# A change to a kernel

A Trainium2 kernel in Tile for eight cores. Each change is traced through the code before it is run; then its result is given, and at the end why.

## The inputs

From the reference program:

~~~python
D_MODEL = 1024
BATCH = 1
SEQ = 2048
DEPTH = 1
CTX_LEN = 256
GRID_W = 64
EPS = 1e-6
NEG_INF = -1e30
GDN_HEADS = 4
GDN_DK = 128
GDN_DV = 128
GDN_QKV = GDN_HEADS * (2 * GDN_DK + GDN_DV)
GDN_WIDTH = GDN_HEADS * GDN_DV
SHORT_CONV = 5
CHUNK = 64
ATT_HEADS = 8
ATT_KV_HEADS = 2
ATT_GROUP = ATT_HEADS // ATT_KV_HEADS
ATT_HD = 64
ATT_WIDTH = ATT_HEADS * ATT_HD
ATT_KV_WIDTH = ATT_KV_HEADS * ATT_HD
WINDOW = 128
ATT_BLOCK = 128
ROPE_BASE = 10000.0
AXIS_DIM = ATT_HD // 2
STATE_SIZES = (GDN_QKV, 2 * GDN_HEADS, 2 * GDN_HEADS, ATT_KV_WIDTH, ATT_KV_WIDTH)
REST_SIZES = (GDN_WIDTH, ATT_WIDTH, ATT_WIDTH, D_MODEL, D_MODEL)
N_STATE = GDN_QKV + 4 * GDN_HEADS + 2 * ATT_KV_WIDTH
N_IN = N_STATE + GDN_WIDTH + 2 * ATT_WIDTH + 2 * D_MODEL
kernel_name = 'hybrid_gdn_swa_prefix_dit'
_drawn_inputs = setup_float32
def setup_float32(seed: int = 0) -> dict:
    key = jax.random.key(0)
    ks = jax.random.split(key, 18)
    f32 = jnp.float32
    def nrm(k, shape, s):
        return jax.random.normal(k, shape, f32) * s
    x = nrm(ks[0], (BATCH, SEQ, D_MODEL), 1.0)
    c = nrm(ks[1], (BATCH, D_MODEL), 1.0)
    ctx = nrm(ks[2], (BATCH, CTX_LEN, D_MODEL), 1.0)
    c_ctx = nrm(ks[3], (D_MODEL,), 1.0)
    norm_w = 1.0 + nrm(ks[4], (DEPTH, D_MODEL), 0.02)
    w_mod = nrm(ks[5], (DEPTH, D_MODEL, 3 * D_MODEL), 0.5 * D_MODEL ** -0.5)
    b_mod = nrm(ks[6], (DEPTH, 3 * D_MODEL), 0.01)
    w_in = nrm(ks[7], (DEPTH, D_MODEL, N_IN), D_MODEL ** -0.5)
    conv_w = nrm(ks[8], (DEPTH, SHORT_CONV, GDN_QKV), SHORT_CONV ** -0.5)
    a_log = jnp.log(jax.random.uniform(ks[9], (DEPTH, 2, GDN_HEADS), f32, 1.0, 16.0))
    dt = jnp.exp(jax.random.uniform(ks[10], (DEPTH, 2, GDN_HEADS), f32, math.log(1e-3), math.log(1e-1)))
    dt_bias = dt + jnp.log(-jnp.expm1(-dt))
    gdn_norm_w = 1.0 + nrm(ks[11], (DEPTH, GDN_DV), 0.02)
    q_norm_w = 1.0 + nrm(ks[12], (DEPTH, ATT_HD), 0.02)
    k_norm_w = 1.0 + nrm(ks[13], (DEPTH, ATT_HD), 0.02)
    sink = nrm(ks[14], (DEPTH, ATT_HEADS), 0.5)
    w_proj_a = nrm(ks[15], (DEPTH, GDN_WIDTH, D_MODEL), GDN_WIDTH ** -0.5)
    w_proj_b = nrm(ks[16], (DEPTH, ATT_WIDTH, D_MODEL), ATT_WIDTH ** -0.5)
    w_out = nrm(ks[17], (DEPTH, D_MODEL, D_MODEL), D_MODEL ** -0.5)
    return {'x': x, 'c': c, 'ctx': ctx, 'c_ctx': c_ctx, 'norm_w': norm_w, 'w_mod': w_mod,
            'b_mod': b_mod, 'w_in': w_in, 'conv_w': conv_w, 'a_log': a_log, 'dt_bias': dt_bias,
            'gdn_norm_w': gdn_norm_w, 'q_norm_w': q_norm_w, 'k_norm_w': k_norm_w, 'sink': sink,
            'w_proj_a': w_proj_a, 'w_proj_b': w_proj_b, 'w_out': w_out}
def setup_float32(seed=0):
    import zlib
    import numpy as np
    out = dict(_drawn_inputs(seed))
    spreads = {}
    factors = {'ctx': 7.737,
     'c_ctx': 3.769,
     'norm_w': 8.0,
     'b_mod': 8.0,
     'a_log': 3.843,
     'gdn_norm_w': 8.0,
     'q_norm_w': 8.0,
     'k_norm_w': 8.0,
     'sink': 8.0}
    for name, (base, spread) in spreads.items():
        noise = np.random.default_rng([zlib.crc32(name.encode()), seed]).standard_normal(out[name].shape)
        drawn = base * np.exp(spread * noise) if base else spread * noise
        out[name] = jnp.asarray(drawn.astype(out[name].dtype))
    for name, factor in factors.items():
        out[name] = (out[name] * factor).astype(out[name].dtype)
    return out
def setup_inputs():
    return {k: jnp.asarray(v).astype(jnp.bfloat16) for k, v in setup_float32(0).items()}
~~~

## The kernel

This version passes the check below. Parts that the changes do not touch are left out, as marked.

~~~python
import numpy as np
import ml_dtypes
from concourse import mybir
import concourse.bass as bass
from concourse.libnrt import PhysicalAddress, get_dma_mask_from_physical, logical_to_physical_core_id
F32 = mybir.dt.float32
BF = mybir.dt.bfloat16
FP = mybir.dt.float16
U16 = mybir.dt.uint16
ALU = mybir.AluOpType
ACT = mybir.ActivationFunctionType
AX = mybir.AxisListType
GROUPS = [list(range(8))]
NEG = -1.0e30
def input_shard_spec():
    mesh = ("core_a", "core_b", "hbm")
    return {"w_mod": (None, None, mesh), "b_mod": (None, mesh)}
def _tables():
    bf = ml_dtypes.bfloat16
    i = np.arange(128)
    r, c = i[:, None], i[None, :]
    t = {}
    ident = np.eye(128)
    rev = ident[::-1]
    perm = np.stack([ident if p < 4 else rev for p in range(8)]).astype(np.float16)
# ... lines 26 to 56 left out
    for p in range(8):
        for w in range(4):
            lt = p % 4 + 4 - 4 * (w % 2)
            tok = 128 * (lt if p < 4 else 15 - lt) + i
            for ax, pos in ((0, tok // 64), (1, tok % 64)):
# ... lines 62 to 66 left out
                rope[p, :, w, 1, o + 16:o + 32] = np.sin(ang)
    sv = np.zeros((8, 128, 2), np.float32)
    sv[4:, :, 0] = 1.0
    sv[:4, :, 1] = 1.0
    def raw16(a, lead):
        return np.ascontiguousarray(a).view(np.uint16).reshape(a.shape[:lead] + (-1,))
    id8 = np.broadcast_to(ident.astype(np.float16), (8, 128, 128))
    t["a"] = np.concatenate([raw16(perm, 2), raw16(id8, 2), raw16(sv, 2)], 2)
    t["b"] = np.concatenate([raw16(cb, 1), raw16(lvs, 1)], 1)
    t["p"] = np.concatenate([raw16(rope.astype(np.float32), 2), raw16(am, 2)], 2)
    return t
def kernel(tc, ins, outs):
    nc = tc.nc
    out = outs[0]
    tab = {k: nc.inline_tensor(v, name="tab_" + k) for k, v in _tables().items()}
    pid = nc.partition_id()
    s = pid // 4
    h = pid % 4
    x, w_in = ins["x"], ins["w_in"]
    from contextlib import ExitStack
    es = ExitStack()
    P1 = es.enter_context(tc.sbuf_pool(name="p1", bufs=1))
    PX = es.enter_context(tc.sbuf_pool(name="px", bufs=3))
    PS = es.enter_context(tc.psum_pool(name="ps", bufs=1))
    PR = es.enter_context(tc.sbuf_pool(name="pr", bufs=1))
    PY = es.enter_context(tc.sbuf_pool(name="py", bufs=1))
    def ps_a(shape, dt=F32):
        return PS.tile(shape, dt, tag="a", bufs=4, name="psa")
    def ps_b(shape, dt=F32):
        return PS.tile(shape, dt, tag="b", bufs=1, name="psb")
    def ps_d(shape, dt=F32):
        return PS.tile(shape, dt, tag="d", bufs=1, name="psd")
    def ps_s(shape, dt=F32):
        return PS.tile(shape, dt, tag="a", bufs=4, name="pss")
    V, A, T, G, S = nc.vector, nc.scalar, nc.tensor, nc.gpsimd, nc.sync
    cT = P1.tile([128, 2, 8], BF, name="cT")
    S.dma_start(out=cT[:, 0, :], in_=ins["c"][0, :].rearrange("(p k) -> p k", p=128))
    A.dma_start(out=cT[:, 1, :], in_=ins["c_ctx"].rearrange("(p k) -> p k", p=128))
    wmod = PR.tile([128, 8, 384], BF, name="wmod", offset=41792)
    S.dma_start(out=wmod[:], in_=ins["w_mod"][0].rearrange("(p k) n -> p k n", p=128))
    bmod = P1.tile([128, 3], BF, name="bmod")
    A.dma_start(out=bmod[:], in_=ins["b_mod"][0].rearrange("(m p) -> p m", p=128))
    nw = P1.tile([128, 8], BF, name="nw")
    A.dma_start(out=nw[:], in_=ins["norm_w"][0, :].rearrange("(k p) -> p k", p=128))
    ta = P1.tile([128, 260], U16, name="ta")
    S.dma_start(out=ta[:], in_=tab["a"][bass.ds(pid, 1)].rearrange("o p f -> p (o f)"))
    perm, ident = ta[:, 0:128].bitcast(FP), ta[:, 128:256].bitcast(FP)
    sv = ta[:, 256:260].bitcast(F32)
    xw2 = P1.tile([128, 2, 1024], BF, name="xw2")
    nx = [0]
    def load_x(src):
        t = PY.tile([128, 1024], FP, name="xt%d" % nx[0], offset=2048 * (nx[0] % 8))
        nx[0] += 1
        S.dma_start(out=t[:].bitcast(BF), in_=src)
        return t
    xts = {}
    for i in range(2):
        xts["c%d" % i] = load_x(ins["ctx"][0, bass.ds(128 * i + s * (128 - 256 * i), 128), :])
    for i in range(4):
        xts["l%d" % i] = load_x(x[0, bass.ds(128 * i + s * (1920 - 256 * i), 128), :])
    wi = w_in[0].rearrange("(k p) n -> p k n", p=128)
    wq = PR.tile([128, 8, 3, 128], BF, name="wq", offset=33600)
    for m in range(3):
        S.dma_start(out=wq[:, :, m, :], in_=wi[:, :, bass.ds(h * 128 + 512 * m, 128)])
    cw = P1.tile([128, 5, 3], BF, name="cw")
    for m in range(3):
        S.dma_start(out=cw[:, :, m:m + 1],
                    in_=ins["conv_w"][0, :, bass.ds(h * 128 + 512 * m, 128)].rearrange("t (p o) -> p t o", o=1))
    wbd = P1.tile([128, 8, 16], BF, name="wbd")
    S.dma_start(out=wbd[:], in_=wi[:, :, 1536:1552])
    for i in range(4, 6):
        xts["l%d" % i] = load_x(x[0, bass.ds(128 * i + s * (1920 - 256 * i), 128), :])
    tb = P1.tile([128, 1920], U16, name="tb")
    S.dma_start(out=tb[:], in_=tab["b"][:])
    cb = tb[:, 0:1024].bitcast(BF).rearrange("p (a b) -> p a b", a=8)
    Mgt, Mlt, Mle, Mge, ones, identb, NEG1, NEG2 = [cb[:, i, :] for i in range(8)]
    lv = tb[:, 1024:1920].bitcast(FP).rearrange("p (d l c) -> p d l c", d=2, l=7)
    ald = P1.tile([128, 2, 8], BF, name="ald")
    S.dma_start(out=ald[:, 0, :], in_=ins["a_log"].rearrange("o a b -> (o a b)").partition_broadcast(128))
    S.dma_start(out=ald[:, 1, :], in_=ins["dt_bias"].rearrange("o a b -> (o a b)").partition_broadcast(128))
    for j in range(2):
        lt = h + 4 - 4 * j
        S.dma_start(out=xw2[:, j, :], in_=x[0, bass.ds(128 * ((lt + s * (15 - 2 * lt)) % 16), 128), :])
    own = []
    for j in range(2):
        t = PY.tile([128, 1024], FP, name="xt%d" % nx[0], offset=2048 * (nx[0] % 8))
        nx[0] += 1
        own.append((xw2[:, j, :], t[:]))
    for i in range(6, 9):
        xts["l%d" % i] = load_x(x[0, bass.ds(128 * i + s * (1920 - 256 * i), 128), :])
    wza = PR.tile([128, 8, 128], BF, name="wza", offset=39744)
    S.dma_start(out=wza[:], in_=wi[:, :, bass.ds(h * 128 + 1808, 128)])
    gnw = P1.tile([128, 128], BF, name="gnw")
    S.dma_start(out=gnw[:], in_=ins["gdn_norm_w"][0, :].partition_broadcast(128))
    tp = P1.tile([128, 1536], U16, name="tp")
    S.dma_start(out=tp[:], in_=tab["p"][bass.ds(pid, 1)].rearrange("o p f -> p (o f)"))
    rope = tp[:, 0:1024].bitcast(F32).rearrange("p (w t e) -> p w t e", w=4, t=2)
    am = tp[:, 1024:1536].bitcast(BF).rearrange("p (j b c) -> p j b c", j=2, b=2)
    qkw = P1.tile([128, 2, 64], BF, name="qkw")
    S.dma_start(out=qkw[:, 0, :], in_=ins["q_norm_w"][0, :].partition_broadcast(128))
    S.dma_start(out=qkw[:, 1, :], in_=ins["k_norm_w"][0, :].partition_broadcast(128))
    snk = P1.tile([128, 8], BF, name="snk")
    S.dma_start(out=snk[:], in_=ins["sink"][0, :].partition_broadcast(128))
    silc = P1.tile([128, 2, 8], F32, name="silc")
    A.activation(silc[:], cT[:], ACT.Tanh, scale=0.5)
    silb = P1.tile([128, 2, 8], BF, name="silb")
    sil2 = P1.tile([128, 2, 8], F32, name="sil2")
    V.scalar_tensor_tensor(sil2[:], silc[:], 1.0, cT[:], ALU.add, ALU.mult)
    V.tensor_scalar(silb[:], sil2[:], 0.5, None, ALU.mult)
    pm = ps_a([128, 3, 2])
    for m in range(3):
        for k in range(8):
            T.matmul(pm[:, m, :], wmod[:, k, m * 128:(m + 1) * 128], silb[:, :, k], start=(k == 0), stop=(k == 7))
    mine = P1.tile([128, 6], F32, name="mine")
    V.tensor_tensor(mine[:].rearrange("p (m t) -> p m t", t=2), pm[:], bmod[:].unsqueeze(2).to_broadcast([128, 3, 2]), ALU.add)
    mods = P1.tile([128, 8, 6], F32, name="mods")
    with tc.collective(replica_groups=GROUPS, shared_outs=[mods[:]], sems=1) as cc:
        inc = cc.remote_dma_broadcast_einops(mods[:], mine[:], remote_sem=cc.sems[0], repeat="R p f -> S p R f")
        cc.wait_inc(cc.sems[0], inc, acquire=[mods[:]])
    mv = mods[:].rearrange("p r (m t) -> p (r m) t", t=2)
    ssq = P1.tile([128, 16], F32, name="ssq")
    rs = P1.tile([128, 16], F32, name="rs")
    mhalf = P1.tile([128, 16], F32, name="mhalf")
    G.memset(mhalf[:], -0.5)
    def rsqrt(dst, src, eps, e):
        G.tensor_scalar(dst, src, eps, None, ALU.add)
        G.tensor_tensor(dst, dst, e, ALU.pow)
    def norm_group(tiles, j0):
        n = len(tiles)
        for i, (src, dst) in enumerate(tiles):
            col = ssq[:, j0 + i:j0 + i + 1]
            junk = PX.tile([128, 1024], BF, name="junk", tag="w8", bufs=2)
            A.activation(junk[:], src, ACT.Square, scale=1.0 / 32.0, accum_out=col)
        rsqrt(rs[:, j0:j0 + n], ssq[:, j0:j0 + n], 1e-6, mhalf[:, 0:n])
        for i, (src, dst) in enumerate(tiles):
            V.tensor_scalar(dst, src, rs[:, j0 + i:j0 + i + 1], None, ALU.mult)
        return [dst for src, dst in tiles]
    def in_place(*names):
        return [(xts[nm][:].bitcast(BF), xts[nm][:]) for nm in names]
    def ps_c(shape, dt=F32):
        return PS.tile(shape, dt, tag="c", bufs=2, name="psq")
    hT = PR.tile([128, 8, 11, 128], FP, name="hT", offset=0)
    hN = P1.tile([128, 8, 2, 128], FP, name="hN")
    flip = [0]
    def evict_affine(dst, src, k, t):
        flip[0] ^= 1
        if flip[0]:
            A.activation(dst, src, ACT.Identity, scale=scl[:, k, t:t + 1], bias=mv[:, k, t:t + 1])
        else:
            V.tensor_scalar(dst, src, scl[:, k, t:t + 1], mv[:, k, t:t + 1], ALU.mult, ALU.add)
    def transposes(dst, tiles, lo, pmat, t, ps):
        n = len(tiles)
        for k in range(8):
            p = ps([128, n, 128], FP)
            for i in range(n):
                T.transpose(p[:, i, :], tiles[i][:, k * 128:(k + 1) * 128], pmat)
            evict_affine(dst[:, k, lo:lo + n, :], p[:], k, t)
    raw = PR.tile([128, 3, 1028], FP, name="raw", offset=22528)
    rawc = PR.tile([128, 2, 260], FP, name="rawc", offset=28704)
    G.memset(raw[:, :, 0:2], 0.0)
    G.memset(rawc[:, :, 0:2], 0.0)
    G.memset(rawc[:, :, 258:260], 0.0)
    def qkv_group(g, ps):
        for m in (1, 2, 0):
            p = ps([128, 512])
            for k in range(8):
                T.matmul(p[:], wq[:, k, m, :], hT[:, k, 2 + 4 * g:6 + 4 * g, :].rearrange("p a b -> p (a b)"),
                         start=(k == 0), stop=(k == 7))
            A.activation(raw[:, m, 2 + 512 * g:514 + 512 * g], p[:], ACT.Copy)
    dg = PR.tile([128, 5, 3, 128], FP, name="dg", offset=29760)
    def conv_weights():
        wsel = P1.tile([128, 5, 3], F32, name="wsel")
        wtmp = P1.tile([128, 5, 3], F32, name="wtmp")
        for tap in range(5):
            V.tensor_scalar(wtmp[:, tap, :], cw[:, 4 - tap, :], sv[:, 0:1], 0.5, ALU.mult, ALU.mult)
            V.tensor_scalar(wsel[:, tap, :], cw[:, tap, :], sv[:, 1:2], 0.5, ALU.mult, ALU.mult)
        V.tensor_tensor(wsel[:], wsel[:], wtmp[:], ALU.add)
        for tap in range(5):
            for m in range(3):
                V.tensor_scalar(dg[:, tap, m, :], ident, wsel[:, tap, m:m + 1], None, ALU.mult)
    z = P1.tile([128, 10, 3, 128], FP, name="z", tag="z")
    qk = z
    eps2 = P1.tile([128, 2, 5], F32, name="eps2")
    G.memset(eps2[:, 0, :], 128e-6)
    G.memset(eps2[:, 1, :], 1e-6)
    rn = P1.tile([128, 2, 10], F32, name="rn")
    def conv_chunk(c, ps):
        m0 = 1 if c < 2 else 0
        p = ps([128, 3, 128])
        for m in range(m0, 3):
            for tap in range(5):
                src = rawc[:, m - 1, c * 128 + tap:c * 128 + tap + 128] if c < 2 else \
                    raw[:, m, (c - 2) * 128 + tap:(c - 2) * 128 + tap + 128]
                T.matmul(p[:, m, :], src, dg[:, tap, m, :], start=(tap == 0), stop=(tap == 4))
        th = PX.tile([128, 3, 128], F32, name="th", tag="th2", bufs=1)
        A.activation(th[:, m0:3, :], p[:, m0:3, :], ACT.Tanh)
        V.scalar_tensor_tensor(z[:, c, m0:3, :], th[:, m0:3, :], 1.0, p[:, m0:3, :], ALU.add, ALU.mult)
    def l2(c0, c1, m0):
        n = c1 - c0
        for c in range(c0, c1):
            for m in range(m0, 2):
                sq = PX.tile([128, 128], BF, name="sq", bufs=1)
                A.activation(sq[:], z[:, c, m, :], ACT.Square, scale=1.0 if m else 128 ** 0.5, accum_out=rn[:, m, c:c + 1])
        r = rn[:, m0:2, c0:c1]
        G.tensor_tensor(r, r, eps2[:, m0:2, 0:n], ALU.add)
        G.tensor_tensor(r, r, mhalf[:, 0:n * (2 - m0)].rearrange("p (a b) -> p a b", b=n), ALU.pow)
        for m in range(m0, 2):
            V.tensor_tensor(qk[:, c0:c1, m, :], z[:, c0:c1, m, :], rn[:, m, c0:c1].unsqueeze(2).to_broadcast([128, n, 128]), ALU.mult)
    kqT = P1.tile([128, 10, 2, 128], FP, name="kqT", tag="kqT")
    def kq_transposes(c0, c1, m0, ps):
        n = c1 - c0
        p = ps([128, n, 2, 128], FP)
        for i in range(n):
            T.transpose(p[:, i, 0, :], qk[:, c0 + i, 1, :], ident)
            if m0 == 0:
                T.transpose(p[:, i, 1, :], qk[:, c0 + i, 0, :], ident)
        A.activation(kqT[:, c0:c1, 0:2 - m0, :], p[:, :, 0:2 - m0, :], ACT.Copy)
    bd = P1.tile([128, 10, 16], F32, name="bd")
    def bd_proj(c0, c1, ps):
        n = c1 - c0
        p = ps([128, n, 16])
        for i in range(n):
            for k in range(8):
                T.matmul(p[:, i, :], hT[:, k, c0 + i, :], wbd[:, k, :], start=(k == 0), stop=(k == 7))
        V.tensor_copy(bd[:, c0:c1, :], p[:])
    beta8 = P1.tile([128, 10, 8], F32, name="beta8")
    ea = P1.tile([128, 8], F32, name="ea")
    dec = P1.tile([128, 10, 8], F32, name="dec")
    sp = P1.tile([128, 10, 8], F32, name="sp")
    spb = P1.tile([128, 10, 8], F32, name="spb")
    g8 = P1.tile([128, 10, 8], F32, name="g8")
    bt = P1.tile([128, 2, 10], F32, name="bt")
    lnb = P1.tile([128, 2, 10], F32, name="lnb")
    gg = P1.tile([128, 2, 10], BF, name="gg")
    ggf = P1.tile([128, 2, 10], F32, name="ggf")
    eg = P1.tile([128, 3, 2, 10], F32, name="eg")
    egb = P1.tile([128, 2, 10], F32, name="egb")
    negE = P1.tile([128, 2, 10], F32, name="negE")
    def gate_math(c0, c1, ps):
        n = c1 - c0
        A.activation(beta8[:, c0:c1, :], bd[:, c0:c1, 0:8], ACT.Tanh, scale=0.5)
        V.tensor_scalar(beta8[:, c0:c1, :], beta8[:, c0:c1, :], 0.5, 0.5, ALU.mult, ALU.add)
        V.tensor_tensor(dec[:, c0:c1, :], bd[:, c0:c1, 8:16], ald[:, 1:2, :].to_broadcast([128, n, 8]), ALU.add)
        A.activation(sp[:, c0:c1, :], dec[:, c0:c1, :], ACT.Softplus)
        A.activation(spb[:, c0:c1, :], bd[:, c0:c1, 0:8], ACT.Softplus, scale=-1.0)
        V.tensor_tensor(g8[:, c0:c1, :], sp[:, c0:c1, :], ea[:].unsqueeze(1).to_broadcast([128, n, 8]), ALU.mult)
        for d in range(2):
            col = h + 4 * s if d == 0 else h + 4 - 4 * s
            V.tensor_copy(bt[:, d, c0:c1].unsqueeze(2), beta8[:, c0:c1, bass.ds(col, 1)])
            V.tensor_scalar(lnb[:, d, c0:c1].unsqueeze(2), spb[:, c0:c1, bass.ds(col, 1)], -1.0, None, ALU.mult)
            V.tensor_copy(gg[:, d, c0:c1].unsqueeze(2), g8[:, c0:c1, bass.ds(col, 1)])
        V.tensor_copy(ggf[:, :, c0:c1], gg[:, :, c0:c1])
        p = ps([128, 3, 2, n])
        mats = [[Mle, Mgt, ones], [Mge, Mlt, ones]]
        for q in range(3):
            for d in range(2):
                T.matmul(p[:, q, d, :], mats[d][q], gg[:, d, c0:c1], start=True, stop=True)
        A.activation(eg[:, :, :, c0:c1], p[:], ACT.Exp)
        V.tensor_scalar(negE[:, :, c0:c1], eg[:, 0, :, c0:c1], -1.0, None, ALU.mult)
        V.tensor_tensor(egb[:, :, c0:c1], eg[:, 1, :, c0:c1], bt[:, :, c0:c1], ALU.mult)
    def raw_transposes(dst, tiles, lo, pmat, ps):
        n = len(tiles)
        for k in range(8):
            p = ps([128, n, 128], FP)
            for i in range(n):
                T.transpose(p[:, i, :], tiles[i][:, k * 128:(k + 1) * 128], pmat)
            V.tensor_copy(dst[:, k, lo:lo + n, :], p[:])
    def modulate(dst, lo, n, t):
        for k in range(8):
            evict_affine(dst[:, k, lo:lo + n, :], dst[:, k, lo:lo + n, :], k, t)
    ctx_t = norm_group(in_place("c0", "c1"), 0)
    raw_transposes(hT, ctx_t, 0, perm, ps_a)
    first = norm_group(in_place("l0", "l1", "l2", "l3"), 2)
    scl = P1.tile([128, 8, 2], F32, name="scl")
    V.scalar_tensor_tensor(scl[:], mv[:, 8:16, :], 1.0, nw[:].unsqueeze(2).to_broadcast([128, 8, 2]), ALU.add, ALU.mult)
    modulate(hT, 0, 2, 1)
    transposes(hT, first, 2, perm, 0, ps_a)
    conv_weights()
    for m in range(2):
        p = ps_a([128, 256])
        for k in range(8):
            T.matmul(p[:], wq[:, k, 1 + m, :], hT[:, k, 0:2, :].rearrange("p a b -> p (a b)"), start=(k == 0), stop=(k == 7))
        A.activation(rawc[:, m, 2:258], p[:], ACT.Copy)
    A.activation(ea[:], ald[:, 0, :], ACT.Exp)
    V.tensor_scalar(ea[:], ea[:], -1.0, None, ALU.mult)
    offd = P1.tile([128, 128], FP, name="offd")
    V.tensor_scalar(offd[:], ident, -1.0, 1.0, ALU.mult, ALU.add)
    ZL = [P1.tile([128, 7, 5, 128], FP, name="ZL%d" % i, tag="ZL%d" % i) for i in range(2)]
    for d in range(2):
        for l in range(7):
            (V, G)[d].tensor_copy(ZL[d][:, l, :, :], ident.unsqueeze(1).to_broadcast([128, 5, 128]))
    half2 = norm_group(in_place("l4", "l5", "l6", "l7", "l8"), 6)
    own_t = norm_group(own, 11)
    qkv_group(0, ps_a)
    transposes(hT, half2[0:4], 6, perm, 0, ps_c)
    transposes(hT, half2[4:5], 10, perm, 0, ps_c)
    transposes(hN, own_t, 0, ident, 0, ps_b)
    conv_chunk(0, ps_a)
    conv_chunk(1, ps_a)
    for c in range(2, 5):
        conv_chunk(c, ps_a)
    bd_proj(0, 10, ps_a)
    l2(0, 2, 1)
    l2(2, 5, 0)
    gate_math(0, 10, ps_a)
    kq_transposes(0, 2, 1, ps_a)
    kq_transposes(2, 5, 0, ps_a)
    tasks = [(0, c) for c in range(10)] + [(1, c) for c in range(9, 1, -1)]
    NT = len(tasks)
    Rs = [P1.tile([128, n, 4, 128], FP, name="R%d" % i, tag="R%d" % i) for i, n in enumerate((10, 8))]
    def Rt(t):
        return Rs[t // 10][:, t % 10, :, :]
    class Lane:
        def __init__(self, ts):
            self.ts, self.d = ts, tasks[ts[0]][0]
            d, n = self.d, len(ts)
            self.n = n
            self.AW = PX.tile([128, 5, 3, 128], FP, name="AW%d" % d, tag="AW%d" % d, bufs=1)
            self.Um, self.kn, self.kd = [
                PX.tile([128, 5, 128], FP, name=nm + str(d), bufs=1) for nm in ("Um", "kn", "kd")]
            self.AT, self.Tm, self.PT = [self.AW[:, :, i, :] for i in range(3)]
        def decay(self):
            d, n, ts = self.d, self.n, self.ts
            c0 = tasks[ts[0]][1]
            gl = PX.tile([128, 5, 128], BF, name="gl", bufs=2)
            V.tensor_tensor(gl[:, 0:n, :], (Mgt, Mlt)[d].unsqueeze(1).to_broadcast([128, n, 128]),
                            ggf[:, d, c0:c0 + n].unsqueeze(2).to_broadcast([128, n, 128]), ALU.mult)
            G.tensor_copy(self.Tm[:, 0:n, :], ident.unsqueeze(1).to_broadcast([128, n, 128]))
            G.tensor_copy(self.Um[:, 0:n, :], ident.unsqueeze(1).to_broadcast([128, n, 128]))
            self.Dm = PX.tile([128, 5, 128], FP, name="Dm", tag="Dm", bufs=2)
            for b0 in range(0, n, 4):
                m = min(4, n - b0)
                p = ps_a([128, m, 128])
                for i in range(m):
                    T.matmul(p[:, i, :], gl[:, b0 + i, :], (Mle, Mge)[d], start=True, stop=False)
                    T.matmul(p[:, i, :], identb, (NEG1, NEG2)[d], start=False, stop=True)
                for i in range(m):
                    c = c0 + b0 + i
                    A.activation(self.Dm[:, b0 + i, :], p[:, i, :], ACT.Exp, bias=lnb[:, d, c:c + 1])
        def products(self, kk, cmin):
            n, c0 = self.n, tasks[self.ts[0]][1]
            for lo, hi, w in ((c0, min(2, c0 + n), 1), (max(2, c0), c0 + n, 2)):
                if lo < hi:
                    V.tensor_tensor(self.AW[:, lo - c0:hi - c0, 0:2 * w - 1:2, :], kk[:, lo - cmin:hi - cmin, 0:w, :],
                                    self.Dm[:, lo - c0:hi - c0, :].unsqueeze(2).to_broadcast([128, hi - lo, w, 128]), ALU.mult)
            dst = self.AT[:, 0:n, :]
            V.tensor_tensor(dst, dst, ident.unsqueeze(1).to_broadcast([128, n, 128]), ALU.add)
        def scaled(self):
            d, n = self.d, self.n
            c0 = tasks[self.ts[0]][1]
            for dst, by in ((self.kn, negE), (self.kd, egb)):
                G.tensor_tensor(dst[:, 0:n, :], qk[:, c0:c0 + n, 1, :], by[:, d, c0:c0 + n].unsqueeze(2).to_broadcast([128, n, 128]), ALU.mult)
        def level(self, l):
            d, n = self.d, self.n
            AT, Tm, Um, Z = self.AT, self.Tm, self.Um, ZL[self.d]
            b = 1 << l
            def first(ap):
                return ap.rearrange("p n (a w b) -> p n a w b", w=2, b=b)[:, :, :, d, :]
            def second(ap):
                return ap.rearrange("p n (a w b) -> p n a w b", w=2, b=b)[:, :, :, 1 - d, :]
            def h4(ap):
                return ap.rearrange("p n (a b) -> p n a b", b=b)
# ... lines 429 to 460 left out
        def maps(self):
# ... lines 462 to 473 left out
            for i, t in enumerate(ts):
# ... lines 475 to 479 left out
                if c >= 2:
                    qd = PX.tile([128, 128], FP, name="qd", bufs=2)
# ... lines 482 to 491 left out
    def both(lanes, l):
        gens = [ln.level(l) for ln in lanes]
        for _ in range(2):
            for g in gens:
                next(g)
    def setup(*lanes):
        cmin = min(tasks[t][1] for ln in lanes for t in ln.ts)
        kk = PX.tile([128, 5, 2, 128], FP, name="kk", bufs=1)
# ... lines 500 to 512 left out
    def run(*lanes):
        setup(*lanes)
        for l in range(7):
            both(lanes, l)
        for ln in lanes:
            ln.maps()
# ... lines 519 to 527 left out
    zs = PR.tile([128, 8, 128], FP, name="zs", offset=33600)
    thz = PR.tile([128, 8, 128], FP, name="thz", offset=30720)
    for c0 in (0, 4):
# ... lines 531 to 539 left out
    for lo, hi in ((5, 7), (7, 10)):
# ... lines 541 to 544 left out
    qks = P1.tile([128, 2, 64], F32, name="qks")
# ... lines 546 to 548 left out
    for lo, hi, r in ((0, 2, 1), (2, 4, 0)):
# ... lines 550 to 552 left out
    def weights(src, nm):
        w = PX.tile([128, 8, src.shape[2]], BF, name=nm, tag="w8", bufs=2)
        S.dma_start(out=w[:], in_=src)
        return w
    wgs = {}
    wkv = PR.tile([128, 8, 256], BF, name="wkv", offset=41792)
    S.dma_start(out=wkv[:], in_=wi[:, :, 1552:1808])
# ... lines 560 to 565 left out
    krs = P1.tile([128, 16], F32, name="krs")
    qrs = P1.tile([128, 16], F32, name="qrs")
    vv = P1.tile([128, 8, 2, 65], BF, name="vv")
    G.memset(vv[:, :, :, 64:65], 1.0)
    kr = PX.tile([128, 4, 128], F32, name="kr", tag="y1", bufs=1)
    kmine = P1.tile([128, 2, 384], BF, name="kmine")
# ... lines 572 to 583 left out
    qr = PY.tile([128, 2, 512], F32, name="qr", offset=0)
# ... lines 585 to 589 left out
    def norm_rope(E, src, n, nr, nt, g, rstd, w0, wrow, pool2, off, nm):
        t1 = PR.tile([128, n, 64], F32, name="t1" + nm, offset=22528)
        t2 = PR.tile([128, nr, 64], F32, name="t2" + nm, offset=26624)
# ... lines 593 to 607 left out
        dst = pool2.tile([128, 64 * n], FP, name=nm + "rt", **off)
# ... lines 609 to 611 left out
    kT = P1.tile([128, 2, 8, 128], FP, name="kT")
    qT = P1.tile([128, 2, 8, 128], FP, name="qT")
# ... lines 614 to 624 left out
    kall = PY.tile([128, 16, 384], BF, name="kall", offset=4096)
    with tc.collective(replica_groups=GROUPS, shared_outs=[kall[:]], sems=1, alternate_barrier_sems=True) as cc:
        inc = cc.remote_dma_broadcast_einops(kall[:].rearrange("p (r j) f -> p r (j f)", j=2), kmine[:].rearrange("p j f -> p (j f)"),
                                             remote_sem=cc.sems[0], repeat="R p f -> S p R f")
        cc.wait_inc(cc.sems[0], inc, acquire=[kall[:]])
    q = (h + 5) // 8
    for w, rank, j in ((0, 4 * s + (h + 3) % 4, 1 - (h + 3) // 4), (2, (pid + 1 + 3 * q) % 8, 0),
                       (3, 4 * s + (h + 3) % 4, 1), (5, 4 * s + (h + 1) % 4, 1 - (h + 1) // 4)):
        src = kall[:, bass.ds(2 * rank + j, 1), :].rearrange("p o f -> p (o f)")
        G.tensor_copy(kT[0:64, :, w, :], src[0:64, 0:256].bitcast(FP).rearrange("p (g e) -> p g e", g=2))
        G.tensor_copy(vv[:, w, :, 0:64], src[:, 256:384].rearrange("p (g e) -> p g e", g=2))
    o1 = PR.tile([128, 8, 128], FP, name="o1", offset=35648)
    def scan_step(t, S_prev, dst=None):
# ... lines 638 to 644 left out
        Sn = PX.tile([128, 128], BF, name="Sn", bufs=4)
# ... lines 646 to 666 left out
    smine = P1.tile([128, 128], BF, name="smine")
    s0 = P1.tile([128, 128], BF, name="s0")
    last = V.tensor_copy(smine[:], st)
    with tc.collective(replica_groups=GROUPS, shared_outs=[s0[:]], sems=1, alternate_barrier_sems=True) as cc:
        for arm in tc.SwitchCoreId([mybir.EngineType.Pool]):
# ... lines 672 to 676 left out
            cc.remote_dma(s0[:], smine[:], remote_sem=cc.sems[0], pid=to.pnc, routing_id=to.rid, dma_engine_mask=mask)
            cc.wait_inc(cc.sems[0], bin(back).count("1"), acquire=[s0[:]])
    lb.maps()
    wpa = P1.tile([128, 4, 1024], BF, name="wpa", tag="ZL0")
    S.dma_start(out=wpa[:], in_=ins["w_proj_a"][0].rearrange("(k p) n -> p k n", p=128))
    wo = []
    for i in range(2):
        w = P1.tile([128, 4, 1024], BF, name="wo%d" % i, tag=("R0", "ZL1")[i])
        S.dma_start(out=w[:], in_=ins["w_out"][0, 512 * i:512 * i + 512].rearrange("(k p) n -> p k n", p=128))
        wo.append(w)
    yall = [P1.tile([128, 8, 128], BF, name="yall0", tag="z"), PX.tile([128, 8, 128], BF, name="yall1", tag="AW0", bufs=1)]
    oss = P1.tile([128, 8], F32, name="oss")
    st = s0[:]
    for g in range(2):
        osum = PX.tile([128, 4, 128], F32, name="osum", tag="jk", bufs=1)
# ... lines 692 to 695 left out
        junk = PX.tile([128, 128], BF, name="junko", bufs=1)
        lo = 4 - 4 * g
# ... lines 698 to 700 left out
        ya = PX.tile([128, 4, 128], FP, name="ya", bufs=1)
        V.tensor_tensor(osum[:], osum[:], oss[:, lo:lo + 4].unsqueeze(2).to_broadcast([128, 4, 128]), ALU.mult)
        V.tensor_tensor(ya[:], osum[:], zs[:, lo:lo + 4, :], ALU.mult)
        yaT = PR.tile([128, 2, 4, 128], BF, name="yaT%d" % g, offset=37696 + 2048 * g)
# ... lines 705 to 709 left out
        with tc.collective(replica_groups=GROUPS, shared_outs=[yall[g][:]], sems=1, alternate_barrier_sems=True) as cc:
            inc = cc.remote_dma_broadcast_einops(yall[g][:], yaT[:].rearrange("p a b f -> p (a b) f"), remote_sem=cc.sems[0],
                                                 rearrange="R p s f -> s p R f")
            cc.wait_inc(cc.sems[0], inc, acquire=[yall[g][:]])
    for j in range(2):
        p = ps_c([64, 8, 128], FP)
# ... lines 716 to 718 left out
    ybT = P1.tile([128, 4, 256], BF, name="ybT")
    nmx = P1.tile([128, 2, 8], F32, name="nmx")
    mx5 = P1.tile([128, 2, 5, 8], F32, name="mx5")
    nm2 = P1.tile([128, 2, 8, 33], FP, name="nm2")
    esx = P1.tile([128, 2, 8], F32, name="esx")
    G.memset(nm2[:], 0.0)
    def scores(j, kv):
        for b in range(5):
            p = ps_c([128, 4, 128])
            for e in range(4):
                T.matmul(p[:, e, :], qT[:, j, 4 * kv + e, :], kT[:, kv, (6, 7, 3 * j + 1, 3 * j, 3 * j + 2)[b], :], start=True, stop=(b < 3))
                if b >= 3:
                    T.matmul(p[:, e, :], identb, am[:, j, b - 3, :], start=False, stop=True)
            V.tensor_reduce(mx5[:, j, b, 4 * kv:4 * kv + 4], p[:], AX.X, ALU.max)
# ... lines 733 to 746 left out
    def values(j, kv):
        if kv == 0:
            ybs[j] = PX.tile([128, 8, 64], F32, name="yb", tag="y1", bufs=1)
            recs[j] = PX.tile([128, 8], F32, name="rec", bufs=2)
        if kv == 0:
            pT = PX.tile([128, 5, 4, 128], FP, name="pT", bufs=1)
        else:
            pT = PY.tile([128, 5, 4, 128], FP, name="pU", offset=8192)
        order = [6, 7, 3 * j + 1, 3 * j, 3 * j + 2]
        for b in range(5):
            p = ps_c([128, 4, 128])
            T.matmul(p[:], kT[:, kv, order[b], :], qT[:, j, 4 * kv:4 * kv + 4, :], start=True, stop=(b < 3))
            if b >= 3:
                T.matmul(p[:], am[:, j, b - 3, :], identb.unsqueeze(1).to_broadcast([128, 4, 128]), start=False, stop=True)
            A.activation(pT[:, b, :, :], p[:], ACT.Exp)
        po = ps_b([128, 4, 65])
# ... lines 763 to 765 left out
        r4 = recs[j][:, 4 * kv:4 * kv + 4].unsqueeze(2)
        V.tensor_tensor(r4, po[:, :, 64:65], esx[:, j, 4 * kv:4 * kv + 4].unsqueeze(2), ALU.add)
        V.reciprocal(r4, r4)
        V.tensor_tensor(ybs[j][:, 4 * kv:4 * kv + 4, :], po[:, :, 0:64], r4.to_broadcast([128, 4, 64]), ALU.mult)
    def finish(j):
        yb = ybs[j]
        ybb = PX.tile([128, 512], FP, name="ybb", tag="ybb", bufs=1)
        V.scalar_tensor_tensor(ybb[:], yb[:].rearrange("p a b -> p (a b)"), 0.5, zbs[:, j, :], ALU.mult, ALU.mult)
        p = ps_d([128, 4, 128], FP)
        for b in range(4):
            T.transpose(p[:, b, :], ybb[:, b * 128:(b + 1) * 128], ident)
        A.activation(ybT[:, :, j * 128:(j + 1) * 128], p[:], ACT.Copy)
        for m in (0, 4):
            p = (ps_b if m else ps_d)([128, 4, 128])
            for e in range(4):
                for k in range(4):
                    T.matmul(p[:, e, :], wpb[:, k, (m + e) * 128:(m + e + 1) * 128], ybT[:, k, 128 * j:128 * j + 128], start=(k == 0), stop=(k == 3))
            V.scalar_tensor_tensor(yb2[:, j, m:m + 4, :], tgs[1][:, m:m + 4, 128 * j:128 * j + 128], 1.0, p[:], ALU.add, ALU.mult)
    scores(0, 0)
    scores(0, 1)
# ... lines 786 to 789 left out
    tgs = [PR.tile([128, 8, 256], FP, name="tg%d" % i, offset=41792 + 4096 * i) for i in range(2)]
    def gate(gi):
        wg = wgs[gi]
        for m in range(2):
            p = ps_d([128, 2, 256])
            for e in range(2):
                for k in range(8):
                    T.matmul(p[:, e, :], wg[:, k, (2 * m + e) * 128:(2 * m + e + 1) * 128],
                             hN[:, k, :, :].rearrange("p a b -> p (a b)"), start=(k == 0), stop=(k == 7))
            e0 = 4 * (gi % 2) + 2 * m
            A.activation(tgs[gi // 2][:, e0:e0 + 2, :], p[:], ACT.Tanh, scale=0.5)
    for gi in (2, 3, 0, 1):
        gate(gi)
    zbs = P1.tile([128, 2, 512], FP, name="zbs")
    for j in range(2):
# ... lines 805 to 807 left out
        th = PX.tile([128, 512], F32, name="thzb", tag="th2", bufs=1)
        A.activation(th[:], p[:], ACT.Tanh, scale=0.5)
        V.scalar_tensor_tensor(zbs[:, j, :], th[:], 1.0, p[:], ALU.add, ALU.mult)
    gbc = P1.tile([128, 8, 128], BF, name="gbc")
    ghi = P1.tile([128, 8], F32, name="ghi")
    V.tensor_scalar(ghi[:], mv[:, 16:24, 0], 0.5, None, ALU.mult)
    for q in range(2):
        p = ps_b([128, 4, 128])
        gdg = PX.tile([128, 5, 128], BF, name="gdg", tag="Dm", bufs=2)
        for k in range(4):
            V.tensor_scalar(gdg[:, k, :], identb, ghi[:, 4 * q + k:4 * q + k + 1], None, ALU.mult)
        T.matmul(p[:], ones, gdg[:, 0:4, :], start=True, stop=True)
        A.activation(gbc[:, 4 * q:4 * q + 4, :], p[:], ACT.Copy)
    wpb = PX.tile([128, 4, 1024], BF, name="wpb", tag="w8", bufs=2)
    S.dma_start(out=wpb[:], in_=ins["w_proj_b"][0].rearrange("(k p) n -> p k n", p=128))
    yb2 = PY.tile([128, 2, 8, 128], FP, name="yb2", offset=4096)
    values(0, 0)
    values(0, 1)
    finish(0)
    values(1, 0)
    values(1, 1)
    yT = P1.tile([128, 2, 8, 128], BF, name="yT", tag="kqT")
    omine = PY.tile([128, 2, 1024], BF, name="omine", offset=0)
    every = [PR.tile([128, 8, 1024], BF, name="every0", offset=0)]
    every += [PR.tile([128, 8, 512], BF, name="every%d" % (1 + q), offset=16384 + 8192 * q) for q in range(2)]
    for ev in every:
        for r in range(8):
            z0 = G.memset(ev[:, r, :].bitcast(F32), 0.0)
            tc.add_manual_dep(z0.ins, last.ins.name, mybir.DependencyInfo(mybir.DependencyClass.Sync, mybir.DependencyReason.DATA))
    ov = out[0].rearrange("(t p) d -> p t d", p=128)
    def send(i, src, t0, o):
        ev, n = every[i], src.shape[1]
        for arm in tc.SwitchCoreId([mybir.EngineType.Pool]):
            rank = arm.logical % 8
            phys = [logical_to_physical_core_id(arm.logical - rank + r, arm.node_id_4, trn_type="TRN2") for r in range(8)]
            to = PhysicalAddress.from_phys(phys[0])
            masks = [get_dma_mask_from_physical(c, phys[0]) for c in phys]
            cc.remote_dma(ev[:, rank, :], src, remote_sem=cc.sems[i], pid=to.pnc, routing_id=to.rid,
                          dma_engine_mask=masks[rank])
            if rank == 0:
                cc.wait_inc(cc.sems[i], sum(bin(m).count("1") for m in masks), acquire=[ev[:]])
        S.dma_start(out=ov[:, t0:t0 + 4, o:o + n], in_=ev[:, 0:4, :])
        for r in range(4, 8):
            S.dma_start(out=ov[:, 19 - t0 - r, o:o + n], in_=ev[:, r, :])
    with tc.collective(replica_groups=GROUPS, shared_outs=[ev[:] for ev in every], sems=3, alternate_barrier_sems=True) as cc:
        for j in range(2):
            if j:
                finish(1)
            for m in range(0, 8, 4):
                p = ps_a([128, 4, 128])
                for e in range(4):
                    for k in range(4):
                        T.matmul(p[:, e, :], wpa[:, k, (m + e) * 128:(m + e + 1) * 128],
                                 yall[j][:, bass.ds(4 * s + k, 1), :].rearrange("p o f -> p (o f)"), start=(k == 0), stop=(k == 3))
                y1 = PX.tile([128, 4, 128], F32, name="y1", tag="th2", bufs=1)
                V.scalar_tensor_tensor(y1[:], tgs[0][:, m:m + 4, 128 * j:128 * j + 128], 1.0, p[:], ALU.add, ALU.mult)
                V.tensor_tensor(yT[:, j, m:m + 4, :], y1[:], yb2[:, j, m:m + 4, :], ALU.add)
            for q in range(2):
                p = ps_a([128, 512])
                for k in range(8):
                    T.matmul(p[:], yT[:, j, k, :], wo[k // 4][:, k % 4, q * 512:(q + 1) * 512], start=(k == 0), stop=(k == 7))
                og = PX.tile([128, 512], F32, name="og", tag="jk", bufs=1)
                V.tensor_tensor(og[:], p[:], gbc[:, 4 * q:4 * q + 4, :].rearrange("p a b -> p (a b)"), ALU.mult)
                V.tensor_tensor(omine[:, j, q * 512:(q + 1) * 512], og[:], xw2[:, j, q * 512:(q + 1) * 512], ALU.add)
                if j:
                    send(1 + q, omine[:, 1, q * 512:(q + 1) * 512], 0, q * 512)
            if not j:
                send(0, omine[:, 0, :], 4, 0)
    es.close()
~~~

## The check

Each version is built for the chip and then run in the instruction-level simulator with its race detector on. The run must end, and the outputs must be finite and agree with the reference within bounds. A version can fail by a data race, a semaphore race, a deadlock, NaN or inf, wrong values, a read of memory that it has not written, or a refusal by the build. The simulator fills memory that was never written with NaN and refuses most reads of bytes that still belong to an earlier tile. Tile gives a tile its slot at its first write; tiles of one tag take their slots in the order in which the code first writes them, while other ready work may be reordered; a deadlock over slots is found when the kernel is built.

## Change 1, to the kernel above

~~~diff
--- before.py
+++ after.py
@@ -137,10 +137,13 @@
     for i in range(4, 6):
         xts["l%d" % i] = load_x(x[0, bass.ds(128 * i + s * (1920 - 256 * i), 128), :])
     tb = P1.tile([128, 1920], U16, name="tb")
-    S.dma_start(out=tb[:], in_=tab["b"][:])
     cb = tb[:, 0:1024].bitcast(BF).rearrange("p (a b) -> p a b", a=8)
     Mgt, Mlt, Mle, Mge, ones, identb, NEG1, NEG2 = [cb[:, i, :] for i in range(8)]
     lv = tb[:, 1024:1920].bitcast(FP).rearrange("p (d l c) -> p d l c", d=2, l=7)
+    xr = P1.tile([128, 3, 1024], FP, name="xr", tag="R1")
+    for i in range(6, 9):
+        xts["l%d" % i] = xr[:, i - 6, :]
+        S.dma_start(out=xr[:, i - 6, :].bitcast(BF), in_=x[0, bass.ds(128 * i + s * (1920 - 256 * i), 128), :])
     ald = P1.tile([128, 2, 8], BF, name="ald")
     S.dma_start(out=ald[:, 0, :], in_=ins["a_log"].rearrange("o a b -> (o a b)").partition_broadcast(128))
     S.dma_start(out=ald[:, 1, :], in_=ins["dt_bias"].rearrange("o a b -> (o a b)").partition_broadcast(128))
@@ -152,8 +155,7 @@
         t = PY.tile([128, 1024], FP, name="xt%d" % nx[0], offset=2048 * (nx[0] % 8))
         nx[0] += 1
         own.append((xw2[:, j, :], t[:]))
-    for i in range(6, 9):
-        xts["l%d" % i] = load_x(x[0, bass.ds(128 * i + s * (1920 - 256 * i), 128), :])
+    S.dma_start(out=tb[:], in_=tab["b"][:])
     wza = PR.tile([128, 8, 128], BF, name="wza", offset=39744)
     S.dma_start(out=wza[:], in_=wi[:, :, bass.ds(h * 128 + 1808, 128)])
     gnw = P1.tile([128, 128], BF, name="gnw")
@@ -189,8 +191,7 @@
     mhalf = P1.tile([128, 16], F32, name="mhalf")
     G.memset(mhalf[:], -0.5)
     def rsqrt(dst, src, eps, e):
-        G.tensor_scalar(dst, src, eps, None, ALU.add)
-        G.tensor_tensor(dst, dst, e, ALU.pow)
+        G.scalar_tensor_tensor(dst, src, eps, e, ALU.add, ALU.pow)
     def norm_group(tiles, j0):
         n = len(tiles)
         for i, (src, dst) in enumerate(tiles):
@@ -238,17 +239,14 @@
         wsel = P1.tile([128, 5, 3], F32, name="wsel")
         wtmp = P1.tile([128, 5, 3], F32, name="wtmp")
         for tap in range(5):
-            V.tensor_scalar(wtmp[:, tap, :], cw[:, 4 - tap, :], sv[:, 0:1], 0.5, ALU.mult, ALU.mult)
-            V.tensor_scalar(wsel[:, tap, :], cw[:, tap, :], sv[:, 1:2], 0.5, ALU.mult, ALU.mult)
-        V.tensor_tensor(wsel[:], wsel[:], wtmp[:], ALU.add)
+            G.tensor_scalar(wtmp[:, tap, :], cw[:, 4 - tap, :], sv[:, 0:1], 0.5, ALU.mult, ALU.mult)
+            G.tensor_scalar(wsel[:, tap, :], cw[:, tap, :], sv[:, 1:2], 0.5, ALU.mult, ALU.mult)
+        G.tensor_tensor(wsel[:], wsel[:], wtmp[:], ALU.add)
         for tap in range(5):
             for m in range(3):
-                V.tensor_scalar(dg[:, tap, m, :], ident, wsel[:, tap, m:m + 1], None, ALU.mult)
+                G.tensor_scalar(dg[:, tap, m, :], ident, wsel[:, tap, m:m + 1], None, ALU.mult)
     z = P1.tile([128, 10, 3, 128], FP, name="z", tag="z")
     qk = z
-    eps2 = P1.tile([128, 2, 5], F32, name="eps2")
-    G.memset(eps2[:, 0, :], 128e-6)
-    G.memset(eps2[:, 1, :], 1e-6)
     rn = P1.tile([128, 2, 10], F32, name="rn")
     def conv_chunk(c, ps):
         m0 = 1 if c < 2 else 0
@@ -267,9 +265,8 @@
             for m in range(m0, 2):
                 sq = PX.tile([128, 128], BF, name="sq", bufs=1)
                 A.activation(sq[:], z[:, c, m, :], ACT.Square, scale=1.0 if m else 128 ** 0.5, accum_out=rn[:, m, c:c + 1])
-        r = rn[:, m0:2, c0:c1]
-        G.tensor_tensor(r, r, eps2[:, m0:2, 0:n], ALU.add)
-        G.tensor_tensor(r, r, mhalf[:, 0:n * (2 - m0)].rearrange("p (a b) -> p a b", b=n), ALU.pow)
+        for m in range(m0, 2):
+            rsqrt(rn[:, m, c0:c1], rn[:, m, c0:c1], 1e-6 if m else 128e-6, mhalf[:, 0:n])
         for m in range(m0, 2):
             V.tensor_tensor(qk[:, c0:c1, m, :], z[:, c0:c1, m, :], rn[:, m, c0:c1].unsqueeze(2).to_broadcast([128, n, 128]), ALU.mult)
     kqT = P1.tile([128, 10, 2, 128], FP, name="kqT", tag="kqT")
@@ -324,23 +321,11 @@
         A.activation(eg[:, :, :, c0:c1], p[:], ACT.Exp)
         V.tensor_scalar(negE[:, :, c0:c1], eg[:, 0, :, c0:c1], -1.0, None, ALU.mult)
         V.tensor_tensor(egb[:, :, c0:c1], eg[:, 1, :, c0:c1], bt[:, :, c0:c1], ALU.mult)
-    def raw_transposes(dst, tiles, lo, pmat, ps):
-        n = len(tiles)
-        for k in range(8):
-            p = ps([128, n, 128], FP)
-            for i in range(n):
-                T.transpose(p[:, i, :], tiles[i][:, k * 128:(k + 1) * 128], pmat)
-            V.tensor_copy(dst[:, k, lo:lo + n, :], p[:])
-    def modulate(dst, lo, n, t):
-        for k in range(8):
-            evict_affine(dst[:, k, lo:lo + n, :], dst[:, k, lo:lo + n, :], k, t)
     ctx_t = norm_group(in_place("c0", "c1"), 0)
-    raw_transposes(hT, ctx_t, 0, perm, ps_a)
-    first = norm_group(in_place("l0", "l1", "l2", "l3"), 2)
     scl = P1.tile([128, 8, 2], F32, name="scl")
     V.scalar_tensor_tensor(scl[:], mv[:, 8:16, :], 1.0, nw[:].unsqueeze(2).to_broadcast([128, 8, 2]), ALU.add, ALU.mult)
-    modulate(hT, 0, 2, 1)
-    transposes(hT, first, 2, perm, 0, ps_a)
+    transposes(hT, ctx_t, 0, perm, 1, ps_a)
+    transposes(hT, norm_group(in_place("l0", "l1", "l2", "l3"), 2), 2, perm, 0, ps_a)
     conv_weights()
     for m in range(2):
         p = ps_a([128, 256])
@@ -829,27 +814,30 @@
     yT = P1.tile([128, 2, 8, 128], BF, name="yT", tag="kqT")
     omine = PY.tile([128, 2, 1024], BF, name="omine", offset=0)
     every = [PR.tile([128, 8, 1024], BF, name="every0", offset=0)]
-    every += [PR.tile([128, 8, 512], BF, name="every%d" % (1 + q), offset=16384 + 8192 * q) for q in range(2)]
+    pieces = [(0, 512), (512, 256), (768, 256)]
+    every += [PR.tile([128, 8, n], BF, name="every%d" % (1 + i), offset=16384 + 16 * o) for i, (o, n) in enumerate(pieces)]
     for ev in every:
         for r in range(8):
             z0 = G.memset(ev[:, r, :].bitcast(F32), 0.0)
             tc.add_manual_dep(z0.ins, last.ins.name, mybir.DependencyInfo(mybir.DependencyClass.Sync, mybir.DependencyReason.DATA))
     ov = out[0].rearrange("(t p) d -> p t d", p=128)
-    def send(i, src, t0, o):
+    def send(i, src, o):
         ev, n = every[i], src.shape[1]
         for arm in tc.SwitchCoreId([mybir.EngineType.Pool]):
             rank = arm.logical % 8
             phys = [logical_to_physical_core_id(arm.logical - rank + r, arm.node_id_4, trn_type="TRN2") for r in range(8)]
             to = PhysicalAddress.from_phys(phys[0])
             masks = [get_dma_mask_from_physical(c, phys[0]) for c in phys]
-            cc.remote_dma(ev[:, rank, :], src, remote_sem=cc.sems[i], pid=to.pnc, routing_id=to.rid,
+            cc.remote_dma(ev[:, rank if rank < 4 else 11 - rank, :], src, remote_sem=cc.sems[i], pid=to.pnc, routing_id=to.rid,
                           dma_engine_mask=masks[rank])
             if rank == 0:
                 cc.wait_inc(cc.sems[i], sum(bin(m).count("1") for m in masks), acquire=[ev[:]])
-        S.dma_start(out=ov[:, t0:t0 + 4, o:o + n], in_=ev[:, 0:4, :])
-        for r in range(4, 8):
-            S.dma_start(out=ov[:, 19 - t0 - r, o:o + n], in_=ev[:, r, :])
-    with tc.collective(replica_groups=GROUPS, shared_outs=[ev[:] for ev in every], sems=3, alternate_barrier_sems=True) as cc:
+        if i == 0:
+            S.dma_start(out=ov[:, 4:12, :], in_=ev[:])
+        else:
+            S.dma_start(out=ov[:, 0:4, o:o + n], in_=ev[:, 0:4, :])
+            A.dma_start(out=ov[:, 12:16, o:o + n], in_=ev[:, 4:8, :])
+    with tc.collective(replica_groups=GROUPS, shared_outs=[ev[:] for ev in every], sems=4, alternate_barrier_sems=True) as cc:
         for j in range(2):
             if j:
                 finish(1)
@@ -862,15 +850,15 @@
                 y1 = PX.tile([128, 4, 128], F32, name="y1", tag="th2", bufs=1)
                 V.scalar_tensor_tensor(y1[:], tgs[0][:, m:m + 4, 128 * j:128 * j + 128], 1.0, p[:], ALU.add, ALU.mult)
                 V.tensor_tensor(yT[:, j, m:m + 4, :], y1[:], yb2[:, j, m:m + 4, :], ALU.add)
-            for q in range(2):
-                p = ps_a([128, 512])
+            for i, (o, n) in enumerate(pieces if j else [(0, 512), (512, 512)]):
+                p = ps_a([128, n])
                 for k in range(8):
-                    T.matmul(p[:], yT[:, j, k, :], wo[k // 4][:, k % 4, q * 512:(q + 1) * 512], start=(k == 0), stop=(k == 7))
+                    T.matmul(p[:], yT[:, j, k, :], wo[k // 4][:, k % 4, o:o + n], start=(k == 0), stop=(k == 7))
                 og = PX.tile([128, 512], F32, name="og", tag="jk", bufs=1)
-                V.tensor_tensor(og[:], p[:], gbc[:, 4 * q:4 * q + 4, :].rearrange("p a b -> p (a b)"), ALU.mult)
-                V.tensor_tensor(omine[:, j, q * 512:(q + 1) * 512], og[:], xw2[:, j, q * 512:(q + 1) * 512], ALU.add)
+                V.tensor_tensor(og[:, 0:n], p[:], gbc[:].rearrange("p a b -> p (a b)")[:, o:o + n], ALU.mult)
+                V.tensor_tensor(omine[:, j, o:o + n], og[:, 0:n], xw2[:, j, o:o + n], ALU.add)
                 if j:
-                    send(1 + q, omine[:, 1, q * 512:(q + 1) * 512], 0, q * 512)
+                    send(1 + i, omine[:, 1, o:o + n], o)
             if not j:
-                send(0, omine[:, 0, :], 4, 0)
+                send(0, omine[:, 0, :], 0)
     es.close()
~~~

### Trace

1. The hunks, in order.
 - a) `tb`'s DMA moves below the `own` loop. `l6..l8` leave `load_x` for `xr`, a `P1` tile of tag `R1`.
 - b) `rsqrt` becomes one `G.scalar_tensor_tensor`.
 - c) `conv_weights` moves from `V` to `G`. `eps2` goes, and `l2` calls `rsqrt` once per `m`.
 - d) `raw_transposes` and `modulate` go. The context takes `transposes(..., 1, ps_a)` after `scl`.
 - e) `every` becomes four tiles in `PR`. `send` changes its row index and its output DMAs, one of them on `A`. `sems` goes from 3 to 4.
 - f) The last projection loops over `pieces`, with `p`, `og`, `gbc` and `omine` sliced by `o` and `n`.

2. Is `tb` read before its moved DMA? Between the tile call and the DMA, `tb` is used only in `cb = tb[:, 0:1024]...`, the unpacked `Mgt...` views and `lv`, which are views and no instructions. The printed instructions that read them are in `gate_math`, `decay` and later, all issued after `S.dma_start(out=tb[:], in_=tab["b"][:])`. The write precedes every printed read, and `conv_weights` uses `ident` from `ta`, not `tb`.

3. `xr` is 3·1024·2 = 6144 bytes. `R1` is `Rs[1]`, n = 8: 8·4·128·2 = 8192 bytes. The slot keeps its size, so `P1` does not grow; removing `eps2` frees 64 bytes (40, padded to a multiple of 32). For i = 6, 7, 8 the index is `xr[:, 0..2, :]`, each [128,1024], the shape of the DRAM slice. `xts["l6"]` is now a view rather than a tile, and `in_place` applies `[:]` and `.bitcast(BF)`. A view of a view is taken elsewhere in the same manner (`ta[:, 256:260].bitcast(F32)`, then `sv[:, 0:1]`). Both types are 2 bytes wide.

4. Can `xr` and `Rs[1]` deadlock over the one slot? `xr` is written by the early DMAs and in place by `norm_group(... "l8")`, and is last read by `transposes(hT, half2[0:4], 6, ...)` and `transposes(hT, half2[4:5], 10, ...)`. `Rs[1]` serves tasks 10 to 17 through `Rt`; its writes are presumably in `maps`, partly left out. Beside their sources, those transposes and their evictions need `scl`, `mv`, `perm` and PSUM slots of tag `c`, nothing from `Rs[1]`. The first writes come in code order `xr`, then `Rs[1]`, and the second waits for the release. No cycle is visible.

5. Effect on `PY`: the counter gave c0,c1 = 0,1; l0..l3 = 2..5; l4,l5 = 6,7. The `own` tiles take 8 and 9, hence offsets 0 and 2048, as before, because they were already numbered before `l6`. Offsets 4096 to 8192 are simply no longer reused for l6..l8. Nothing reads them under an old name.

6. Is the new `rsqrt` the same function and legal? `G.scalar_tensor_tensor(dst, src, eps, e, ALU.add, ALU.pow)` has the argument order of `V.scalar_tensor_tensor(sil2[:], silc[:], 1.0, cT[:], ALU.add, ALU.mult)`: (src + eps) pow e. All operands are F32 in SBUF, so the PSUM ban on GpSimd does not bite. `pow` on `G` already ran as a `tensor_tensor`. The Trainium skill does not say whether GpSimd takes the three-operand form; this is a residual risk of refusal. In-place operation in `l2` reads and writes the same elements, one for one. For partitions, the Trainium skill's GPSIMD page gives each core its own 16, and here input and output share partitions; successive instructions through `rn` stay on the same cores.

7. `l2` by hand: (0,2,1) runs m = 1 only, n = 2, eps 1e-6. (2,5,0) runs m = 0 with 128e-6 and m = 1 with 1e-6, n = 3, `mhalf[:, 0:3]`. These are the values that `eps2[:, 0]` and `eps2[:, 1]` held. No printed line still names `eps2`; the left-out lines cannot be searched. `mhalf` has 16 columns, enough for n = 5.

8. `conv_weights` on `G`: `cw` BF, `sv` F32 [128,1], `wsel` F32, `dg` FP16, all SBUF. `wsel[:, tap, m:m + 1]` is a per-partition pointer scalar, on the same start quadrant as its input. `dg` at 29760 ends at 29760 + 3840 = 33600, where `wq` begins; unchanged. The reader is the matmul in `conv_chunk`, another engine, for which Tile adds the wait. Could `G` be stuck behind the first collective? That collective needs `mine` from `V`, which needs `pm`, and neither reads `dg`. No circular wait.

9. Context path: `scl` is now written before the context's eviction, and `evict_affine` reads `scl[:, k, 1:2]` and `mv[:, k, 1:2]`. `p` is [128,2,128] FP16, 512 bytes, one bank, and all eight k write `hT[:, k, 0:2, :]`. The four `a` slots fill while the `mods` exchange is pending. Does that exchange need an `a` slot? It needs `pm`, allocated earlier and released at `mine`. So the slots drain once `mods` arrive. The fp16 rounding between normalizing and modulating on PSUM eviction disappears; values do not worsen.

10. `every`: tile 0 is 0..16384. `every1`: offset 16384, 8·512·2 = 8192, end 24576. `every2`: offset 16384 + 16·512 = 24576, 4096 bytes, end 28672. `every3`: 16384 + 16·768 = 28672, end 32768. They are disjoint and end where the old two did. Memsets cover all eight rows of each; 256 BF viewed as F32 is 128 elements. Each memset keeps its manual dependency on `last`.

11. Rows: ranks 0..3 write rows 0..3; rank 4 writes 7, 5 writes 6, 6 writes 5, 7 writes 4. Old tile 0: rank 4 went to `ov` 19−4−4 = 11, rank 7 to 8. New: `ov[:, 4:12, :]` puts row 7 at 11 and row 4 at 8. For the last three: old rank 4 to 15, rank 7 to 12; new `ov[:, 12:16]` takes rows 4..7, row 7 at 15, row 4 at 12. They agree. The shapes [128,8,1024] and [128,4,n] match. The index is a Python integer from `arm.logical`.

12. Semaphores: `send(0)` uses `cc.sems[0]`; i = 0, 1, 2 use `sems[1..3]`; `sems=4` covers them. Each is met by the eight senders' masks, with the unchanged sum on rank 0. Does the `A.dma_start` escape the wait? It reads `ev`, which `acquire=[ev[:]]` marks, and follows in code; Tile orders readers of the tile on any engine. The `S` and `A` DMAs write different `ov` tiles, so their lack of mutual order harms nothing. On other ranks the output reads memset zeros, which are written.

13. Projection: j = 0 uses (0,512),(512,512); j = 1 uses (0,512),(512,256),(768,256), covering 1024 columns. `p` is at most 2048 bytes, one bank, and each group starts with `start=(k == 0)` in its own tile. `og[:, 0:n]` is written then read over the same n. `gbc` flattened at `o:o+n` equals the old blocks: 512 is block 4. `send` takes `omine[:, 1, o:o + n]`, n matching `every[1+i]`.

14. Weighing: no certain fault was found. The riskiest new memory access is the R1 write over `xr`, closed by the half2 transposes being its last reads, with the slot handed on only afterwards. The remaining doubt is the build's acceptance of `G.scalar_tensor_tensor` with `pow`, then the left-out lines. The forecast is a pass.

Verdict before the run: it passes the check (chance of passing: 85 in 100).

### Result

The version was refused by the build.

~~~text
ValueError: I-250: Engine Pool is invalid for TensorScalarPtr instruction. Must be DVE. A scalar_tensor_tensor runs only on the Vector engine (DVE), and the compiler refuses the program. Use nc.vector.scalar_tensor_tensor
~~~

## Trying a fix

Step 6 left exactly this open as a residual risk. The message's I-250 names engine Pool and a scalar_tensor_tensor, and the only one issued on `G` is the body of `rsqrt`, which `norm_group` and `l2` both call. The repair must give `(src + eps) pow e` in forms that Pool takes.

~~~diff
--- before.py
+++ after.py
@@ -192,5 +192,6 @@
     G.memset(mhalf[:], -0.5)
     def rsqrt(dst, src, eps, e):
-        G.scalar_tensor_tensor(dst, src, eps, e, ALU.add, ALU.pow)
+        G.tensor_scalar(dst, src, eps, None, ALU.add)
+        G.tensor_tensor(dst, dst, e, ALU.pow)
     def norm_group(tiles, j0):
         n = len(tiles)
~~~

The two restored instructions are the pair that the passing kernel ran on `G`, in place on the same partitions, and `l2` now hands them [128, n] slices with the immediate 128e-6 or 1e-6. No tile is added, so no space total moves. The refusal may have hidden a later fault: the Pool `tensor_scalar` calls with pointer scalars in `conv_weights`, the slot of `xr`, or the four receive tiles. Those were traced without a fault, so a pass is likely. Chance of passing: 82 in 100.

The patched version passed the check.

The pass confirms that the patch cures the fault for the check; the patched version was not run on a chip. It gives up only the fused instruction: `l2(2, 5, 0)` now issues four instructions on `G` for its two rows of `rn`, where the kernel before the change issued two. The pass covers the change's other hunks together, and no run tested one of them alone.

## Why change 1 failed

The rule comes from the message: a `scalar_tensor_tensor` runs only on the Vector engine, and the refusal depends on the engine alone, not on `pow`, the shapes or the memory. Before the change the helper used `G.tensor_scalar` and then `G.tensor_tensor`, two forms that the build accepts on `G`, and every printed `scalar_tensor_tensor` was on `V`.

On a chip. The build refuses this version, so no program exists and nothing reaches a chip.

The trace in hindsight. Step 6 quoted the deciding line, then took only the argument order from `V.scalar_tensor_tensor(sil2[:], silc[:], 1.0, cT[:], ALU.add, ALU.mult)`, which stands on another engine. It named a residual risk of refusal, yet step 14 still forecast a pass. The printed code gave a warning, though not the rule: the old helper spent two `G` instructions, and the printed uses of the fused form before the change are all on `V`.

Step 8 also never asked whether `G.tensor_scalar` accepts `sv[:, 0:1]` and `wsel[:, tap, m:m + 1]` as pointer scalars; it checked only memory and quadrant. The patched version keeps those lines, so the build accepts them.

Step 9 is wrong that an fp16 rounding disappears. `norm_group` already rounds to fp16 in the `xts` tiles, and the removed `V.tensor_copy` only moved fp16 values from PSUM into the fp16 `hT`. No rounding is gained or lost, and the refusal does not turn on it. The row, offset and column counts in steps 10, 11 and 13 recount correctly.

To carry over. When a change fuses two GpSimd instructions into one, check that the fused instruction exists on that engine; `scalar_tensor_tensor` is accepted only on the Vector engine, and uses on `V` show nothing for `G`.
